# A change to a kernel

A Trainium2 kernel in raw Bass. Each change is traced through the code before it is run; then its result is given, and at the end why.

## The inputs

From the reference program:

~~~python
D_MODEL = 1024
BATCH = 1
SEQ = 512
DEPTH = 2
CTX_LEN = 256
GRID_W = 64
HEAD_DIM = 64
N_HEADS_A = (D_MODEL // 2) // HEAD_DIM
N_KV_A = N_HEADS_A // 4
GQA_GROUP = N_HEADS_A // N_KV_A
WINDOW = 128
BLOCK = 128
BAND = BLOCK + 2 * WINDOW
CONV_CH = D_MODEL // 4
CONV_W = 3
DIFF_DIM = 32
N_HEADS_C = (D_MODEL // 4) // (2 * DIFF_DIM)
N_EXPERTS = 16
EXPERT_FF = D_MODEL
CAPACITY_FACTOR = 2
ROPE_THETA = 10000.0
EPS = 1e-6
NEG_INF = -1e30
A_Q = N_HEADS_A * HEAD_DIM
A_KV = N_KV_A * HEAD_DIM
C_QK = N_HEADS_C * 2 * DIFF_DIM
C_V = N_HEADS_C * 2 * DIFF_DIM
PROJ_SPLITS = (A_Q, A_KV, A_KV, CONV_CH, CONV_CH, CONV_CH, C_QK, C_QK, C_V)
PROJ_DIM = A_Q + 2 * A_KV + 3 * CONV_CH + 2 * C_QK + C_V
MIX_DIM = A_Q + CONV_CH + C_V
kernel_name = 'hybrid_parallel_heads_ec_moe_dit'
_drawn_inputs = setup_inputs
def setup_inputs(seed: int = 0) -> dict:
    key = jax.random.key(seed)
    ks = jax.random.split(key, 20)
    D = D_MODEL
    f32 = jnp.float32
    def nrm(k, shape, s):
        return jax.random.normal(k, shape, f32) * s
    return {
        'x': nrm(ks[0], (BATCH, SEQ, D), 1.0),
        'c': nrm(ks[1], (BATCH, D), 1.0),
        'ctx': nrm(ks[2], (BATCH, CTX_LEN, D), 1.0),
        'c_ctx': nrm(ks[3], (D,), 1.0),
        'w_ada': nrm(ks[4], (DEPTH, D, 6 * D), 0.5 * D ** -0.5),
        'b_ada': nrm(ks[5], (DEPTH, 6 * D), 0.02),
        'norm1': 1.0 + nrm(ks[6], (DEPTH, D), 0.02),
        'norm2': 1.0 + nrm(ks[7], (DEPTH, D), 0.02),
        'w_in': nrm(ks[8], (DEPTH, D, PROJ_DIM), D ** -0.5),
        'w_out': nrm(ks[9], (DEPTH, MIX_DIM, D), MIX_DIM ** -0.5),
        'attn_sink': nrm(ks[10], (DEPTH, N_HEADS_A), 0.5),
        'conv_w': nrm(ks[11], (DEPTH, CONV_W, CONV_CH), CONV_W ** -0.5),
        'diff_lambda': nrm(ks[12], (DEPTH, 4, DIFF_DIM), 0.1),
        'diff_subln': 1.0 + nrm(ks[13], (DEPTH, 2 * DIFF_DIM), 0.02),
        'router': nrm(ks[14], (DEPTH, D, N_EXPERTS), D ** -0.5),
        'w_gate': nrm(ks[15], (DEPTH, N_EXPERTS, D, EXPERT_FF), D ** -0.5),
        'w_up': nrm(ks[16], (DEPTH, N_EXPERTS, D, EXPERT_FF), D ** -0.5),
        'w_down': nrm(ks[17], (DEPTH, N_EXPERTS, EXPERT_FF, D), EXPERT_FF ** -0.5),
        'norm_final': 1.0 + nrm(ks[18], (D,), 0.02),
    }
def setup_inputs(seed=0):
    import zlib
    import numpy as np
    out = dict(_drawn_inputs(seed))
    spreads = {}
    factors = {'norm1': 5.367,
     'norm2': 6.235,
     'attn_sink': 8.0,
     'diff_subln': 190.915,
     'norm_final': 23.819,
     'diff_lambda': 2.739}
    for name, (base, spread) in spreads.items():
        noise = np.random.default_rng([zlib.crc32(name.encode()), seed]).standard_normal(out[name].shape)
        drawn = base * np.exp(spread * noise) if base else spread * noise
        out[name] = __import__('jax').numpy.asarray(drawn.astype(out[name].dtype))
    for name, factor in factors.items():
        out[name] = (out[name] * factor).astype(out[name].dtype)
    return out
~~~

## The kernel

This version passes the check below. Parts that the changes do not touch are left out, as marked.

~~~python
import math
from contextlib import ExitStack
import numpy as np
import concourse.bass as bass
from concourse import mybir
F32 = mybir.dt.float32
F32R = mybir.dt.float32r
BF16 = mybir.dt.bfloat16
U32 = mybir.dt.uint32
ALU = mybir.AluOpType
ACT = mybir.ActivationFunctionType
AX_X = mybir.AxisListType.X
P = 128
# ... lines 14 to 17 left out
RING = 12
SLOT = 2048
HEAD = 64
DIFF = 32
CAPACITY_FACTOR = 2
# ... lines 23 to 32 left out
        for axis in ((pos // GRID_W).astype(np.float32), (pos % GRID_W).astype(np.float32)):
# ... lines 34 to 40 left out
def by_partition(w, rows, cols=None):
# ... lines 42 to 47 left out
def small_columns(c, c_ctx, norm1, norm2, conv_w, diff_subln, b_ada, attn_sink, diff_lambda):
    rows = [a.reshape(-1, P) for a in (c, c_ctx, norm1, norm2, conv_w, np.tile(diff_subln, (1, 2)), b_ada)]
    flat = [np.broadcast_to(a.reshape(1, -1), (P, a.size)) for a in (attn_sink, diff_lambda)]
    return np.ascontiguousarray(np.concatenate([a.T for a in rows] + flat, 1))
def build_program(nc, x, ctx, w_ada, w_in, w_out, router, w_gate, w_up, w_down, norm_final, small_in, rope, out):
    DEPTH, D = w_ada.shape[0], x.shape[2]
    PROJ = 256 * w_in.shape[1]
    SEQ, CTX = x.shape[1], ctx.shape[1]
    NX, NC = SEQ // P, CTX // P
    NB = NX + NC
    T = NB * P
    KD = D // P
    NE = router.shape[3]
    F = w_gate.shape[5]
    KF = F // P
    CAPX, CAPC = CAPACITY_FACTOR * SEQ // NE, CAPACITY_FACTOR * CTX // NE
    CAP = CAPX + CAPC
# ... lines 65 to 71 left out
    UNITS_E = 12
    es = ExitStack()
    def sb(name, shape, dt=F32):
        return es.enter_context(nc.sbuf_tensor(name, shape, dt))
    def sem(name):
        return es.enter_context(nc.semaphore(name))
    res = nc.dram_tensor("residual", (T, D), F32, kind="Internal").ap()
    xnd = nc.dram_tensor("normed_rows", (T, D), F32, kind="Internal").ap()
    ring = sb("ring", [P, RING, SLOT])
    arena_at = nc.sbuf_base
    arena = sb("arena", [P, 25360])
    BIG = 7680
# ... lines 84 to 97 left out
    NPROB = 6
    prob = [area(BIG + 9984 + 769 * n, 769) for n in range(NPROB)]
# ... lines 100 to 121 left out
    xg = [area(BIG + 10240, D), area(MOE1 + 1536, D)]
# ... lines 123 to 125 left out
    work = [area(BIG + 16128, 2 * P), area(MOE1 + 4096, 2 * P)]
# ... lines 127 to 129 left out
    xs = [[area(BIG + 5120 + 8 * CAP * n, 8, CAP) for n in range(2)], [area(MOE1 + 8 * CAPX * n, 8, CAPX) for n in range(2)]]
# ... lines 131 to 133 left out
    ident = sb("ident", [P, P])
# ... lines 135 to 138 left out
    LISTS = 80
    sel = sb("sel", [P, NE])
# ... lines 141 to 149 left out
    mod = sb("mod", [P, DEPTH, 48, 2])
    acol = sb("acol", [P, DEPTH, 2, KD, 2])
# ... lines 152 to 154 left out
    nlam = sb("nlam", [P, DEPTH])
    sublc = sb("sublc", [P, DEPTH])
    stat = sb("stat", [P, 3, NB])
    smx = sb("smx", [P, 3, 8])
    rout = sb("rout", [P, DEPTH, KD, 2 * NE])
    aff = sb("aff", [P, NB, NE])
    affm = sb("affm", [P, 2, NB])
    afft = sb("afft", [P, 2, 96])
    vals = sb("vals", [LISTS, CAPX])
    idx = sb("idx", [LISTS, CAPX], U32)
    vpad = sb("vpad", [LISTS, P])
    ipad = sb("ipad", [LISTS, P])
    high = sb("high", [P, 2 * NE])
    first = sb("first", [P, NE])
    apart = sb("apart", [P, NE])
    token = sb("token", [P, NE])
    spread = sb("spread", [P, 4])
    gT = sb("gT", [P, 2, NE])
    iT = sb("iT", [CAP, NE], U32)
# ... lines 174 to 179 stand in the diff
    psum = es.enter_context(nc.psum_tensor("psum", [P, 4096], F32))
    def bank(b, n=512, off=0):
        return psum[:, b * 512 + off:b * 512 + off + n]
    units = []
# ... lines 184 to 210 left out
    free = sem("ring_free")
    landed = [sem(f"ring_landed{s}") for s in range(RING)]
# ... lines 213 to 223 left out
    def arrive(e, n):
        e.wait_ge(landed[n % RING], 16 * (n // RING + 1))
# ... lines 226 to 234 left out
    dch = sem("dve_chain")
# ... lines 236 to 240 left out
    f_in = [sem(f"final_in{t}") for t in range(NX)]
# ... lines 242 to 246 left out
    def dlink(e, ins):
        chains["d"] += 1
        ins.then_inc(dch, 1)
        e.wait_ge(dch, chains["d"])
# ... lines 251 to 254 left out
    def plink(e, ins):
        chains["p"] += 1
        ins.then_inc(pch, 1)
        e.wait_ge(pch, chains["p"])
    def nq(l):
        return NB if l < DEPTH - 1 else NX
# ... lines 261 to 263 left out
        steps = []
        for kind in "DW":
# ... lines 266 to 306 left out
    def ends(ks):
        return len(ks) > 0 and ks[-1] == KD - 1
    def conv_results(l, i):
        return sum(ends(ks) for _, _, ks in conv_plan(l)[:max(i, 0)])
    ADA_STEPS = (1, 3, 5, 7, 9, 11)
    def ada_at(l, i):
        return 4 + ADA_D + ADA_STEPS.index(i) if l == 0 and i in ADA_STEPS else None
# ... lines 314 to 319 stand in the diff
        s |= dict.fromkeys("pa pb".split(), NB - 1)
        s |= dict.fromkeys("rope ropeb".split(), NX)
        s |= dict.fromkeys("qe qde x1 ort orc oxn ot od oa lp lc lg".split(), n)
        s |= dict.fromkeys("S nm exp".split(), 16 * n)
        s |= dict.fromkeys("rc scaled T c4".split(), 8 * n)
        s |= dict.fromkeys("rl first".split(), 4 * n)
# ... lines 326 to 332 stand in the diff
                  gat=16 * NE, sc=16 * NE, sk=16 * NE if l < DEPTH - 1 else 0, yf=NE + 1,
                  gi=gates * (NE - 2))
        s |= {f"nx{j}": 16 * len(range(j + 3 * (l > 0), NB, 3)) for j in range(3)}
        s |= {f"{name}{j}": 16 * len(range(j, n, 3)) for j in range(3) for name in ("ox", "stx")}
# ... lines 337 to 340 left out
    class Layer:
        def __init__(self, l):
            self.base = {name: sum(SIGNALS[j][name] for j in range(l)) for name in stage_sem}
        def __getitem__(self, name):
            return stage_sem[name]
        def __call__(self, name, value):
            return stage_sem[name], value + self.base[name]
# ... lines 348 to 375 left out
    GATE0, UP, GATE, DOWN, DOWN_LAST = 0, 4, 8, 12, 8
# ... lines 377 to 393 left out
    def _(sp):
        def load(n):
            if n >= RING:
                sp.wait_ge(free, n - RING + 1)
# ... lines 398 to 401 left out
        for l in range(DEPTH):
            base = where[("exp", l)]
# ... lines 404 to 470 left out
    def _(pool):
# ... lines 472 to 489 left out
        plink(pool, pool.affine_select(out=sel[:], in_=sel[:], compare_op=ALU.not_equal, fill=1.0, base=0,
                                       pattern=[[-1, NE]], channel_multiplier=1))
        plink(pool, pool.affine_select(out=sel[:], in_=sel[:], compare_op=ALU.not_equal, fill=1.0, base=-32,
                                       pattern=[[-1, NE]], channel_multiplier=1))
        plink(pool, pool.affine_select(out=sel[:], in_=sel[:], compare_op=ALU.not_equal, fill=1.0, base=-64,
                                       pattern=[[-1, NE]], channel_multiplier=1))
        pool.affine_select(out=sel[:], in_=sel[:], compare_op=ALU.not_equal, fill=1.0, base=-96,
                           pattern=[[-1, NE]], channel_multiplier=1).then_inc(s_const, 1)
        for l in range(DEPTH):
            L = LS[l]
            def rows(b):
# ... lines 501 to 506 left out
            for t in range(NB):
                if t >= 3:
                    pool.wait_ge(*L("xn", t - 2))
                if t >= 3 or l == 0:
                    pool.dma_start(n_x[t % 3], rows(t)).then_inc(L[f"nx{t % 3}"], 16)
                if t == 2:
                    pool.dma_start(ropet, rope).then_inc(L["tab"], 16)
            for st in ATT[l]:
                if st.kind == "D":
                    pool.wait_ge(*L("rc", st.i + 1))
                    u = 2 * st.i
                    p0 = prob[u % NPROB][:, 0:st.keys]
                    pool.tensor_scalar(p0, p0, smx[:, 2, u % 8:u % 8 + 1], None, ALU.mult).then_inc(L["first"], 1)
            tq = nq(l) * P
            pool.wait_ge(*L("mix", 2 * nq(l)))
            pool.tensor_tensor(sqd[:, :, 0:tq], dout[:, :, 0:tq], dout[:, :, 0:tq], ALU.mult).then_inc(L["dsq"], 1)
            pool.wait_ge(*L("AV", 6 * nq(l)))
            for t in range(3):
                pool.dma_start(o_x[t % 3], rows(t)).then_inc(L[f"ox{t % 3}"], 16)
            for t in range(nq(l)):
                pool.wait_ge(*L("x1", t + 1))
                pool.dma_start(res[toks(t), :], o_x[t % 3]).then_inc(L[f"stx{t % 3}"], 16)
                pool.wait_ge(*L("oxn", t + 1))
                pool.dma_start(xnd[toks(t), :], o_n[t % 2]).then_inc(L[f"stn{t % 2}"], 16)
                if t + 3 < nq(l):
                    pool.wait_ge(*L(f"stx{t % 3}", 16 * (t // 3 + 1)))
                    pool.dma_start(o_x[t % 3], rows(t + 3)).then_inc(L[f"ox{t % 3}"], 16)
            for j in range(3):
                pool.wait_ge(*L(f"stx{j}", 16 * len(range(j, nq(l), 3))))
            for j in range(2):
                pool.wait_ge(*L(f"stn{j}", 16 * len(range(j, nq(l), 2))))
            n_tok = CAP if l < DEPTH - 1 else CAPX
            if l == DEPTH - 1:
                pool.wait_ge(*L("x1", nq(l)))
# ... lines 541 to 554 stand in the diff
            gather()
            pool.sem_inc(L["yf"], 1)
            def idle(n):
                return pool.tensor_tensor(perch[:, n, :], perch[:, 4, :], perch[:, 4, :], ALU.add)
            def add_latent():
                pool.indirect_dma_start(out=halves_of,
                                        out_offset=bass.IndirectOffsetOnAxis(ap=sidx[:, 0:1], axis=0),
                                        in_=yg[l][:, 0:512], in_offset=None, compute_op=ALU.add
                                        ).then_inc(L["sc"], 16)
            def add_context():
                pool.indirect_dma_start(out=quarters_of,
                                        out_offset=bass.IndirectOffsetOnAxis(ap=sidx[:, 1:2], axis=0),
# ... lines 567 to 570 left out
            with pool.Fori(0, NE - 2) as e:
                pool.wait_ge(*L("gat", e * 16 + 32))
                pool.wait_ge(*L("xt", e + 2))
                pool.tensor_copy(gidx[0:n_tok, :], iT[0:n_tok, bass.ds(e + 2, 1)]).then_inc(L["gi"], 1)
# ... lines 575 to 578 left out
                pool.tensor_copy(sidx[:, 0:1], jT[:, 0, bass.ds(e, 1)]).then_inc(L["gi"], 1)
                if both:
                    pool.tensor_copy(sidx[:, 1:2], jT[:, 1, bass.ds(e, 1)]).then_inc(L["gi"], 1)
# ... lines 582 to 600 left out
    def _(act):
# ... lines 602 to 608 left out
        act.activation(lam2[:], lam2[:], ACT.Exp).then_inc(s_lam, 1)
        act.wait_ge(s_const, 1)
        for l in range(DEPTH):
# ... lines 612 to 669 left out
            act.wait_ge(*L("ropeb", NX))
# ... lines 671 to 681 left out
            for i in range(len(steps) + 2):
# ... lines 683 to 690 left out
                if i >= 2:
# ... lines 692 to 700 left out
                    if i >= 4 and sums_here(l, steps[i - 4]):
                        act.wait_ge(*L("dss", 1))
                        act.activation(dms[:, 1, 0:nq(l)], dms[:, 0, 0:nq(l)], ACT.Sqrt, bias=eps[:]).then_inc(L["drt"], 1)
            act.wait_ge(s_acol, 2 * l + 2)
            for t in range(nq(l)):
                s = stream(t)
                act.wait_ge(*L("x1", t + 1))
                if t >= 2:
                    act.wait_ge(*L("ot", t - 1))
                    act.wait_ge(*L(f"stn{t % 2}", 16 * (t // 2)))
                alink(act, act.activation(o_n[t % 2], o_x[t % 3], ACT.Square, accum_out=stat[:, 0, t:t + 1]))
                act.activation(stat[:, 1, t:t + 1], stat[:, 0, t:t + 1], ACT.Sqrt, bias=eps[:], scale=1.0 / D
# ... lines 713 to 718 stand in the diff
                for k in range(4, 8):
                    ins = act.activation(o_h[t % 2][:, k, :], bank(5, P, (k - 4) * P), ACT.Identity,
                                         bias=mod[:, l, 24 + k, s:s + 1], scale=acol[:, l, 1, k, s:s + 1])
                ins.then_inc(L["oa"], 1)
                act.wait_ge(*L("lp", t + 1))
# ... lines 724 to 731 stand in the diff
            n_col = 512 if l == DEPTH - 1 else 768
            def silu(e, units_done):
                act.wait_ge(free, units_done)
                act.activation(sg[l][:, 0:n_col], psum[:, 1024:1024 + n_col], ACT.Silu).then_inc(L["silu"], 1)
            for e, _ in body_experts(act):
                silu(e, unit_no(l, e, UP) if isinstance(e, int) and e == 0
# ... lines 738 to 746 left out
    def _(pe):
        mm, tr = pe.matmul, pe.transpose
        pe.wait_ge(s_const, 1)
        pe.wait_ge(s_cs, 1)
        def ada_mm(gi, at=0):
# ... lines 752 to 756 left out
            for h in range(2):
# ... lines 758 to 767 left out
                ins.then_inc(free if gi < 4 else ada_free, 1)
# ... lines 769 to 785 left out
        for l in range(DEPTH):
            L = LS[l]
            last = l == DEPTH - 1
# ... lines 789 to 877 left out
            def scores(st):
# ... lines 879 to 890 left out
                for at, n, k0 in pieces:
                    for x in range(2):
                        s0 = scores_at(st, x) + at
                        if st.kind == "D":
                            g = 2 * st.n + x
                            rows, c = slice(32 * (g % 4), 32 * (g % 4) + 32), g // 4
                            q, key = qdT[rows, c, toks(st.b)], kd[rows, c, k0:k0 + n]
                        else:
                            rows = slice(64 * x, 64 * x + 64)
# ... lines 900 to 998 left out
            def second_gates():
                pe.wait_ge(*L("x1", nq(l) - 1))
                for k in range(KD):
                    r0, c0 = 64 * (k // 4), (k % 4) * P
                    ins = mm(psum[r0:r0 + CAPX, c0:c0 + P], mod[:, l, 40 + k, 0:1].broadcast_to([P, CAPX]),
                             ident[:], start=True, stop=True)
                if not last:
                    for k in range(KD):
                        r0, c0 = 32 * (k // 2), 512 + (k % 2) * P
# ... lines 1008 to 1014 left out
            def mixed_rows(t, ks):
                for k in ks:
# ... lines 1017 to 1021 left out
                    if t == nq(l) - 1 and k % 2 == 1:
                        ins.then_inc(free, 1)
                if t < nq(l) - 1 and ks[-1] == KD - 1:
                    ins.then_inc(L["po"], 1)
            def turned_rows(t):
                pe.wait_ge(*L("oxn", t + 1))
                if t == 0:
                    pe.wait_ge(*L("gxe", 1 if last else 2))
                else:
                    pe.wait_ge(*L("od", t))
                    pe.wait_ge(*L("oa", t))
                for k in range(KD):
                    ins = tr(bank(4, P, k * P), o_n[t % 2][:, k * P:(k + 1) * P], ident[:])
                ins.then_inc(L["ot"], 1)
# ... lines 1036 to 1041 stand in the diff
                        ins = mm(psum[32 * j:32 * j + 32, 3584 + P * (t % 2):3584 + P * (t % 2) + P],
                                 rout[:, l, 4 * r + j, :], o_h[t % 2][:, 4 * r + j, :], start=r == 0, stop=r == 1)
# ... lines 1044 to 1050 stand in the diff
                        pe.wait_ge(*L("x1", i - 1))
                    mixed_rows(i, range(0, 4))
                else:
# ... lines 1054 to 1059 stand in the diff
                    logit_parts(i - 1)
                if i < nq(l):
# ... lines 1062 to 1077 stand in the diff
            def turn_rows(e):
                pe.wait_ge(*L("gat", e * 16 + 16))
                rows = CAPX if last else CAP
                for k in range(KD):
                    ins = tr(bank(0, rows, k * P), xg[l][0:rows, k * P:(k + 1) * P], ident[0:rows, 0:rows])
                ins.then_inc(L["xt"], 1)
            def product(e, m0, b, lhs, lhs_c, between=None):
                for q in range(4):
                    if q == 2 and between:
                        between(e)
                    m = base + m0 + q
                    if last:
                        weights, sem_of, value = long_place(UNITS_E * e + m0 + q)
                        pe.wait_ge(sem_of, value)
                    else:
                        weights = ring[:, m % RING, :]
                        pe.wait_ge(landed[m % RING], e * 16 + 16 * (m // RING + 1))
                    for kk in range(2):
                        k = 2 * q + kk
                        w = weights[:, kk * D:(kk + 1) * D]
                        if last:
                            for n in range(2):
                                ins = mm(psum[64 * n:64 * n + 64, b * 512:(b + 1) * 512], lhs(k),
                                         w[:, n * 512:(n + 1) * 512], start=k == 0, stop=k == KD - 1)
                        else:
                            for n in range(2):
                                for g in range(2):
                                    r0 = 64 * n + 32 * g
                                    ins = mm(psum[r0:r0 + 32, b * 512:(b + 1) * 512], lhs(k)[:, 32 * g:32 * g + 32],
                                             w[:, n * 512:(n + 1) * 512], start=k == 0, stop=k == KD - 1)
                            for j in range(4):
                                ins = mm(psum[32 * j:32 * j + 32, (b + 1) * 512:(b + 1) * 512 + 256], lhs_c(k),
                                         w[:, j * 256:(j + 1) * 256], start=k == 0, stop=k == KD - 1)
                    ins.then_inc(free, 1)
            def turn_gated(e):
                pe.wait_ge(*L("he", e + 1))
                for f in range(4 if last else 6):
                    ins = tr(bank(0, P, f * P), hrow[l][:, f * P:(f + 1) * P], ident[:])
                ins.then_inc(L["th"], 1)
            def latent_in(par):
                return lambda k: xs[l][par][:, k, 0:CAPX]
            def context_in(par):
                return lambda k: xs[l][par][:, k, CAPX:CAP]
            def latent_mid(k):
# ... lines 1122 to 1133 stand in the diff
                pe.wait_ge(*L("hs", e + 1))
                product(e, DOWN, 6, latent_mid, context_mid)
            e = NE - 1
            product(e, UP, 4, latent_in(1), context_in(1))
            turn_gated(e)
            pe.wait_ge(*L("hs", e + 1))
            product(e, DOWN_LAST, 6, latent_mid, context_mid)
    @block.vector
    def _(dve):
        tt, ts, stt = dve.tensor_tensor, dve.tensor_scalar, dve.scalar_tensor_tensor
# ... lines 1144 to 1158 left out
        dve.tensor_reduce(lam2[:].rearrange("p l j -> p (l j)"), lamp[:].rearrange("p l j d -> p (l j) d"),
                          axis=AX_X, op=ALU.add).then_inc(s_lamx, 1)
# ... lines 1161 to 1163 left out
        def ada_row(gi, b=0):
# ... lines 1165 to 1167 left out
            if gi < 4:
                dve.wait_ge(free, where[("ada", l, g)] + 2)
# ... lines 1170 to 1172 left out
        def ada_col(gi, b=1):
# ... lines 1174 to 1177 left out
            tt(mod[:, l, 4 * g:4 * g + 4, :], modsum[:],
               bcol[:, l, 4 * g:4 * g + 4].unsqueeze(2).broadcast_to([P, 4, 2]), ALU.add).then_inc(s_col, 1)
            if g in (3, 9):
                which = 0 if g == 3 else 1
                dve.wait_ge(s_col, gi + 1)
                c0 = 8 if g == 3 else 32
                n0 = 16 + 16 * which + 8 * l
                stt(acol[:, l, which], mod[:, l, c0:c0 + 8, :], 1.0,
                    pack[:, n0:n0 + 8].unsqueeze(2).broadcast_to([P, 8, 2]), ALU.add, ALU.mult).then_inc(s_acol, 1)
        def normed(l, t):
# ... lines 1188 to 1192 left out
            ts(n_n[t % 2], n_x[t % 3], stat[:, 2, t:t + 1], None, ALU.mult).then_inc(L["xn"], 1)
# ... lines 1194 to 1209 left out
        for l in range(DEPTH):
            L = LS[l]
            last = l == DEPTH - 1
# ... lines 1213 to 1252 left out
            for i in range(NB + 1):
# ... lines 1254 to 1257 left out
                if i < NX:
# ... lines 1259 to 1264 left out
                    dve.wait_ge(*(L("ropeb", t) if t else L("rope", NX)))
# ... lines 1266 to 1269 left out
                    tt(rq[t % 2], rq[t % 2], rtmp, ALU.add).then_inc(L["ropeb"], 1)
# ... lines 1271 to 1275 left out
            for col in (0, PADX - 1, PADX, PADX + PADC - 1):
                ins = dve.memset(upad[:, :, col:col + 1], 0.0)
            steps = ATT[l]
            def maximum(st, x):
                u = 2 * st.i + x
                dve.wait_ge(*L("S", u + 1))
# ... lines 1282 to 1287 stand in the diff
                if sums_here(l, st):
                    dve.tensor_copy(dms[:, 0, 0:nq(l)].rearrange("p t c h -> p (t c h)"),
                                    psum[:, a0 + 256:a0 + 256 + 4 * nq(l)]).then_inc(L["dss"], 1)
                if gain_chunk(l, st):
                    t, cc = gain_chunk(l, st)
                    stt(hT[:, 6 + cc, toks(t)], dout[:, cc, toks(t)], sublc[:, l:l + 1], psum[:, a0 + P:a0 + 2 * P],
                        ALU.mult, ALU.mult).then_inc(L["dnorm"], 1)
                dve.tensor_copy((dout[:, st.n // 2, :] if st.kind == "D" else mixc(st.n))[:, toks(st.b)],
                                psum[:, a0:a0 + P]).then_inc(L["mix"], 1)
# ... lines 1297 to 1318 left out
            for i in range(len(steps) + 4):
# ... lines 1320 to 1324 left out
                if ada_at(l, i - 1):
                    ada_row(ada_at(l, i - 1), 7)
                if i >= 4 and steps[i - 4].kind == "W":
                    mixed(steps[i - 4])
# ... lines 1329 to 1361 stand in the diff
                    taps(j, part, i - 1)
# ... lines 1363 to 1368 stand in the diff
                s = stream(t)
                dve.wait_ge(*done_o(l, t))
# ... lines 1371 to 1378 stand in the diff
                for k in range(4):
# ... lines 1380 to 1437 stand in the diff
                dve.wait_ge(*L("xt", e + 1))
                for s, a, b in parts:
                    ins = tt(xs[l][par][:, :, a:b], turned[:, :, a:b],
                             acol[:, l, 1, :, s:s + 1].broadcast_to([P, 8, b - a]), ALU.mult)
                ins.then_inc(L["xm"], 1)
                dve.wait_ge(*L("xm", e + 1))
                for s, a, b in parts:
                    ins = tt(xs[l][par][:, :, a:b], xs[l][par][:, :, a:b],
                             mod[:, l, 24:32, s:s + 1].broadcast_to([P, 8, b - a]), ALU.add)
                ins.then_inc(L["xs"], 1)
            def gated(e, units_done):
                dve.wait_ge(free, units_done)
                dve.wait_ge(*L("silu", e + 1))
                tt(hrow[l][:, 0:n_col], psum[:, 2048:2048 + n_col], sg[l][:, 0:n_col], ALU.mult).then_inc(L["he"], 1)
# ... lines 1452 to 1455 left out
            def rows_out(e, units_done):
                dve.wait_ge(*L("yf", e + 1))
                dve.tensor_copy(gcur[:, 0:n_set], gT[:, 0:n_set, e] if isinstance(e, int)
                                else gT[:, 0:n_set, bass.ds(e, 1)]).then_inc(L["gc"], 1)
                dve.wait_ge(*L("gc", e + 1))
                dve.wait_ge(free, units_done)
                if isinstance(e, int) and e == 0:
                    dve.wait_ge(*L("g2e", 1))
                ins = stt(yg[l][:, 0:512], bank(6), gcur[:, 0:1], g2row[l][:, 0:512], ALU.mult, ALU.mult)
# ... lines 1465 to 1471 stand in the diff
                rows_in(e + 1, 1 - par)
                gated(e, unit_no(l, e, UP + 4))
                hidden_out(e)
            e = NE - 1
            rows_out(e - 1, unit_no(l, e, DOWN + 4 - UNITS_E))
            gated(e, unit_no(l, e, UP + 4))
# ... lines 1478 to 1481 left out
        for t in range(NX):
            dve.wait_ge(f_rms, t + 1)
            dlink(dve, dve.reciprocal(stat[:, 2, t:t + 1], stat[:, 1, t:t + 1]))
            stt(f_x[t], f_x[t], stat[:, 2, t:t + 1], fgain, ALU.mult, ALU.mult).then_inc(f_out, 1)
# ... lines 1486 to 1508 left out
~~~

## The check

Each version is built for the chip and then run in the instruction-level simulator with its race detector on. The run must end, and the outputs must be finite and agree with the reference within bounds. A version can fail by a data race, a semaphore race, a deadlock, NaN or inf, wrong values, a read of memory that it has not written, or a refusal by the build. The simulator fills memory that was never written with NaN and refuses most reads of bytes that still belong to an earlier tile.

## Change 1, to the kernel above

~~~diff
--- before.py
+++ after.py
@@ -174,6 +174,7 @@
     jT = sb("jT", [P, 2, NE], U32)
     gcur = sb("gcur", [P, 2])
     gidx = sb("gidx", [CAP, 1], U32)
+    cidx = sb("cidx", [CAPC, 1], U32)
     sidx = sb("sidx", [P, 2], U32)
     rootx = sb("rootx", [P, 1])
     perch = sb("perch", [1, 5, 2])
@@ -314,6 +315,10 @@
     def reader_before(l, i):
         mine = set(ATT[l][i].pt)
         return max([st.pair + 1 for st in ATT[l][:i] if mine & set(st.pt)], default=0)
+    def list_groups(l):
+        latents = (0, NX, (0, 32), CAPX)
+        return [latents, (NX, NB, (64,), CAPC)] if l < DEPTH - 1 else [latents]
+    LISTS_AT, MERGED_AT = 3840, 256
     def signals(l):
         n = nq(l)
         s = dict.fromkeys("xn rt nt hd ha kvc ta ke vdc tb kde".split(), NB)
@@ -326,7 +331,9 @@
         s |= dict.fromkeys("AV mix".split(), 6 * n)
         s |= dict(dnorm=2 * n)
         s |= dict(cm=6 if l < DEPTH - 1 else 3, cx=3, ce=conv_results(l, 99))
-        s |= dict.fromkeys("dsq dss drt dsr asub aexp aff aT pad rows ri".split(), 1)
+        s |= dict.fromkeys("dsq dss drt dsr li".split(), 1)
+        s |= dict.fromkeys("asub aexp aff aT pad rows ri".split(), len(list_groups(l)))
+        s |= dict(gl=16, xtl=1, xsl=1) if l < DEPTH - 1 else dict(gl=0, xtl=0, xsl=0)
         s |= dict.fromkeys("xt xm xs gc silu he th hs yg".split(), NE)
         gates = 3 if l < DEPTH - 1 else 2
         s |= dict(tab=16, gx=gates, gxe=gates - 1, g2e=1, po=n - 1,
@@ -541,14 +548,24 @@
                 pool.dma_start(fgain, norm_final.rearrange("(a n) -> a n", a=1).broadcast_to([P, D])
                                ).then_inc(s_nf, 16)
             pool.wait_ge(*L("ri", 1))
-            plink(pool, pool.tensor_copy(gidx[0:n_tok, :], iT[0:n_tok, 0:1]))
+            plink(pool, pool.tensor_copy(gidx[0:CAPX, :], iT[0:CAPX, 0:1]))
             halves_of = res.rearrange("t (h n) -> (t h) n", h=2)
             quarters_of = res.rearrange("t (j n) -> (t j) n", j=4)
             def gather():
                 pool.indirect_dma_start(out=xg[l][0:n_tok, :], out_offset=None, in_=xnd,
                                         in_offset=bass.IndirectOffsetOnAxis(ap=gidx[0:n_tok, 0:1], axis=0)
                                         ).then_inc(L["gat"], 16)
-            gather()
+            if l < DEPTH - 1:
+                pool.indirect_dma_start(out=xg[l][0:CAPX, :], out_offset=None, in_=xnd,
+                                        in_offset=bass.IndirectOffsetOnAxis(ap=gidx[0:CAPX, 0:1], axis=0)
+                                        ).then_inc(L["gl"], 16)
+                pool.wait_ge(*L("ri", 2))
+                pool.indirect_dma_start(out=xg[l][CAPX:CAP, :], out_offset=None, in_=xnd,
+                                        in_offset=bass.IndirectOffsetOnAxis(ap=cidx[:, 0:1], axis=0)
+                                        ).then_inc(L["gat"], 16)
+                pool.wait_ge(*L("gl", 16))
+            else:
+                gather()
             pool.wait_ge(*L("gat", 16))
             pool.wait_ge(*L("xt", 1))
             plink(pool, pool.tensor_copy(gidx[0:n_tok, :], iT[0:n_tok, 1:2]))
@@ -713,6 +730,9 @@
                                ).then_inc(L["ort"], 1)
                 act.wait_ge(*L("orc", t + 1))
                 act.activation(o_n[t % 2], o_x[t % 3], ACT.Copy, scale=stat[:, 2, t:t + 1]).then_inc(L["oxn"], 1)
+                if t == NX:
+                    act.wait_ge(*L("asub", 1))
+                    act.activation(aff[:, 0:NX, :], aff[:, 0:NX, :], ACT.Exp).then_inc(L["aexp"], 1)
                 act.wait_ge(*L("ot", t + 1))
                 if t >= 2:
                     act.wait_ge(*L("lg", t - 1))
@@ -724,8 +744,9 @@
                 if t >= 2:
                     act.wait_ge(*L("lg", t - 1))
                 act.activation(lgpart[t % 2], bank(7, P, P * (t % 2)), ACT.Copy).then_inc(L["lc"], 1)
-            act.wait_ge(*L("asub", 1))
-            act.activation(aff[:, 0:nq(l), :], aff[:, 0:nq(l), :], ACT.Exp).then_inc(L["aexp"], 1)
+            b0, b1 = list_groups(l)[-1][0:2]
+            act.wait_ge(*L("asub", len(list_groups(l))))
+            act.activation(aff[:, b0:b1, :], aff[:, b0:b1, :], ACT.Exp).then_inc(L["aexp"], 1)
             act.wait_ge(*L("gx", 2 if l == DEPTH - 1 else 3))
             n_col = 512 if l == DEPTH - 1 else 768
             act.activation(g2row[l][:, 0:n_col], psum[:, 0:n_col], ACT.Copy).then_inc(L["g2e"], 1)
@@ -1036,6 +1057,8 @@
             def logit_parts(t):
                 if t == 0:
                     pe.wait_ge(*L("gxe", 1 if last else 2))
+                if t == NX:
+                    pe.wait_ge(*L("li", 1))
                 for r in range(2):
                     pe.wait_ge(*L("oa" if r else "od", t + 1))
                     for j in range(4):
@@ -1044,7 +1067,22 @@
                 ins.then_inc(L["lp"], 1)
             def logits(t):
                 pe.wait_ge(*L("lc", t + 1))
+                if t == NX:
+                    pe.wait_ge(*L("asub", 1))
                 mm(bank(6, NE, t * NE), lgpart[t % 2], sel[:], start=True, stop=True).then_inc(L["lg"], 1)
+            def turn_lists(g):
+                rows = list_groups(l)[g][2][-1] + NE
+                pe.wait_ge(*L("aff", g + 1))
+                for b in range(2):
+                    ins = tr(psum[0:rows, LISTS_AT + b * P:LISTS_AT + (b + 1) * P], afft[:, b, 0:rows], ident[:])
+                ins.then_inc(L["aT"], 1)
+            def slots_across(g):
+                pe.wait_ge(*L("pad", g + 1))
+                for r0 in list_groups(l)[g][2]:
+                    b, off = (5, 0) if r0 == 64 else (7 - r0 // 32, MERGED_AT)
+                    mm(bank(b, NE, off), vpad[r0:r0 + NE, :], sel[r0:r0 + NE, :], start=True, stop=True)
+                    ins = mm(bank(b, NE, off + NE), ipad[r0:r0 + NE, :], sel[r0:r0 + NE, :], start=True, stop=True)
+                ins.then_inc(L["rows"], 1)
             for i in range(nq(l) + 1):
                 if i < nq(l):
                     if i >= 2:
@@ -1054,6 +1092,8 @@
                     second_gates()
                 if i >= 1:
                     turned_rows(i - 1)
+                if i == NX + 1:
+                    turn_lists(0)
                 if i < nq(l):
                     mixed_rows(i, range(4, 6))
                 if i >= 1:
@@ -1062,16 +1102,12 @@
                     mixed_rows(i, range(6, 8))
                 if i >= 1:
                     logits(i - 1)
-            NR = 48 if last else LISTS
-            pe.wait_ge(*L("aff", 1))
-            for b in range(2):
-                ins = tr(psum[0:NR, 3584 + b * P:3584 + (b + 1) * P], afft[:, b, 0:NR], ident[:])
-            ins.then_inc(L["aT"], 1)
-            pe.wait_ge(*L("pad", 1))
-            for n, r0 in enumerate((0, 32) if last else (0, 32, 64)):
-                mm(bank(7 - n, NE), vpad[r0:r0 + NE, :], sel[r0:r0 + NE, :], start=True, stop=True)
-                ins = mm(bank(7 - n, NE, NE), ipad[r0:r0 + NE, :], sel[r0:r0 + NE, :], start=True, stop=True)
-            ins.then_inc(L["rows"], 1)
+            if last:
+                turn_lists(0)
+                slots_across(0)
+            else:
+                slots_across(0)
+                turn_lists(1)
             pe.wait_ge(*L("ri", 1))
             pe.wait_ge(*L("g2e", 1))
             base = where[("exp", l)]
@@ -1122,12 +1158,53 @@
                 return hTs[l][:, k % 4, 64 * (k // 4):64 * (k // 4) + 64]
             def context_mid(k):
                 return hTs[l][:, 4 + k % 2, 32 * (k // 2):32 * (k // 2) + 32]
-            turn_rows(0)
-            pe.wait_ge(*L("xs", 1))
-            product(0, GATE0, 2, latent_in(0), context_in(0))
+            def part_of_first(m0, b, latents, at_last=None):
+                for q in range(4):
+                    if q == 3 and at_last:
+                        at_last()
+                    m = base + m0 + q
+                    weights = ring[:, m % RING, :]
+                    pe.wait_ge(landed[m % RING], 16 * (m // RING + 1))
+                    for kk in range(2):
+                        k = 2 * q + kk
+                        w = weights[:, kk * D:(kk + 1) * D]
+                        for j in range(4):
+                            r0, n, g = 32 * j, j // 2, j % 2
+                            if latents:
+                                ins = mm(psum[r0:r0 + 32, b * 512:(b + 1) * 512], latent_in(0)(k)[:, 32 * g:32 * g + 32],
+                                         w[:, n * 512:(n + 1) * 512], start=k == 0, stop=k == KD - 1)
+                            else:
+                                ins = mm(psum[r0:r0 + 32, (b + 1) * 512:(b + 1) * 512 + 256], context_in(0)(k),
+                                         w[:, j * 256:(j + 1) * 256], start=k == 0, stop=k == KD - 1)
+                    if not latents:
+                        ins.then_inc(free, 1)
+            def turn_context():
+                pe.wait_ge(*L("gat", 16))
+                for k in range(KD):
+                    ins = tr(bank(0, CAPC, k * P + CAPX), xg[l][CAPX:CAP, k * P:(k + 1) * P], ident[CAPX:CAP, CAPX:CAP])
+                ins.then_inc(L["xt"], 1)
+            if last:
+                turn_rows(0)
+                pe.wait_ge(*L("xs", 1))
+                product(0, GATE0, 2, latent_in(0), context_in(0))
+            else:
+                pe.wait_ge(*L("gl", 16))
+                for k in range(KD):
+                    ins = tr(bank(0, CAPX, k * P), xg[l][0:CAPX, k * P:(k + 1) * P], ident[0:CAPX, 0:CAPX])
+                ins.then_inc(L["xtl"], 1)
+                pe.wait_ge(*L("x1", nq(l)))
+                pe.wait_ge(*L("xsl", 1))
+                part_of_first(GATE0, 2, True, lambda: slots_across(1))
+                part_of_first(UP, 4, True, turn_context)
+                pe.wait_ge(*L("xs", 1))
+                pe.wait_ge(*L("ri", 2))
+                part_of_first(GATE0, 2, False)
+                turn_rows(1)
+                part_of_first(UP, 4, False)
             for e, par in body_experts(pe, written_out=True):
-                turn_rows(e + 1)
-                product(e, UP, 4, latent_in(par), context_in(par))
+                if e or last:
+                    turn_rows(e + 1)
+                    product(e, UP, 4, latent_in(par), context_in(par))
                 pe.wait_ge(*L("xs", e + 2))
                 pe.wait_ge(*L("silu", e + 1))
                 product(e, GATE, 2, latent_in(1 - par), context_in(1 - par), turn_gated)
@@ -1282,6 +1359,8 @@
                 s0 = scores_at(st, x)
                 dve.tensor_reduce(smx[:, 0, u % 8:u % 8 + 1], psum[:, s0:s0 + st.width], axis=AX_X, op=ALU.max,
                                   negate=True).then_inc(L["nm"], 1)
+            def weights(st):
+                return [prob[(2 * st.i + x) % NPROB][:, 0:st.keys] for x in range(2)]
             def mixed(st):
                 dve.wait_ge(*L("AV", st.pair + 1))
                 a0 = values_at(st)
@@ -1329,33 +1408,29 @@
                 if i >= 6 and sums_here(l, steps[i - 6]):
                     dve.wait_ge(*L("drt", 1))
                     dve.reciprocal(dms[:, 2, 0:nq(l)], dms[:, 1, 0:nq(l)]).then_inc(L["dsr"], 1)
-                if i < len(steps):
-                    maximum(steps[i], 0)
                 if 1 <= i <= len(steps):
                     st = steps[i - 1]
                     u = 2 * st.i % 8
+                    p0, p1 = weights(st)
                     dve.wait_ge(*L("exp", 2 * st.i + 2))
                     dve.reciprocal(smx[:, 2, u:u + 2], smx[:, 1, u:u + 2]).then_inc(L["rc"], 1)
+                    dve.wait_ge(*L("rc", st.i + 1))
+                    if st.kind == "D":
+                        r = smx[:, 2, u + 1:u + 2]
+                        tt(r, r, nlam[:, l:l + 1], ALU.mult).then_inc(L["rl"], 1)
+                    else:
+                        ts(p0, p0, smx[:, 2, u:u + 1], None, ALU.mult)
+                        ts(p1, p1, smx[:, 2, u + 1:u + 2], None, ALU.mult).then_inc(L["scaled"], 1)
                 if i < len(steps):
+                    maximum(steps[i], 0)
                     maximum(steps[i], 1)
                 if 1 <= i <= len(steps) and steps[i - 1].kind == "D":
                     st = steps[i - 1]
                     u = 2 * st.i % 8
-                    dve.wait_ge(*L("rc", st.i + 1))
-                    r = smx[:, 2, u + 1:u + 2]
-                    tt(r, r, nlam[:, l:l + 1], ALU.mult).then_inc(L["rl"], 1)
-                if 1 <= i <= len(steps):
-                    st = steps[i - 1]
-                    u, v = 2 * st.i % 8, 2 * st.i % NPROB
-                    p0, p1 = prob[v][:, 0:st.keys], prob[v + 1][:, 0:st.keys]
-                    if st.kind == "D":
-                        dve.wait_ge(*L("rl", st.i + 1))
-                        dve.wait_ge(*L("first", st.i + 1))
-                        stt(p0, p1, smx[:, 2, u + 1:u + 2], p0, ALU.mult, ALU.add).then_inc(L["scaled"], 1)
-                    else:
-                        dve.wait_ge(*L("rc", st.i + 1))
-                        ts(p0, p0, smx[:, 2, u:u + 1], None, ALU.mult)
-                        ts(p1, p1, smx[:, 2, u + 1:u + 2], None, ALU.mult).then_inc(L["scaled"], 1)
+                    p0, p1 = weights(st)
+                    dve.wait_ge(*L("rl", st.i + 1))
+                    dve.wait_ge(*L("first", st.i + 1))
+                    stt(p0, p1, smx[:, 2, u + 1:u + 2], p0, ALU.mult, ALU.add).then_inc(L["scaled"], 1)
                 if i >= 3 and i - 3 < len(steps) and steps[i - 3].closes and steps[i - 3].kind == "D":
                     mixed(steps[i - 3])
                 if ends(ks) and j // 2 == 1:
@@ -1363,6 +1438,75 @@
             for r in range(1 if last else 2):
                 dve.wait_ge(*L("gx", r + 1))
                 dve.tensor_copy(g1row[r], bank(4 + 2 * r, D)).then_inc(L["gxe"], 1)
+            def per_block(col, b0, b1):
+                return affm[:, col, b0:b1].unsqueeze(2).broadcast_to([P, b1 - b0, NE])
+            def shifted(g):
+                b0, b1 = list_groups(l)[g][0:2]
+                lgt = bank(6, (b1 - b0) * NE, b0 * NE).rearrange("p (b e) -> p b e", e=NE)
+                dve.wait_ge(*L("lg", b1))
+                dlink(dve, dve.tensor_reduce(affm[:, 0, b0:b1], lgt, axis=AX_X, op=ALU.max))
+                tt(aff[:, b0:b1, :], lgt, per_block(0, b0, b1), ALU.subtract).then_inc(L["asub"], 1)
+            def affinities(g):
+                b0, b1 = list_groups(l)[g][0:2]
+                dve.wait_ge(*L("aexp", g + 1))
+                dlink(dve, dve.tensor_reduce(affm[:, 0, b0:b1], aff[:, b0:b1, :], axis=AX_X, op=ALU.add))
+                dlink(dve, dve.reciprocal(affm[:, 1, b0:b1], affm[:, 0, b0:b1]))
+                for b in range(b0, b1, 2):
+                    ins = tt(afft[:, :, 16 * b:16 * b + NE], aff[:, b:b + 2, :],
+                             affm[:, 1, b:b + 2].unsqueeze(2).broadcast_to([P, 2, NE]), ALU.mult)
+                ins.then_inc(L["aff"], 1)
+            def list_rows(g):
+                rows = list_groups(l)[g][2]
+                return slice(rows[0], rows[-1] + NE)
+            def lists_in(g):
+                rows = list_rows(g)
+                dve.wait_ge(*L("aT", g + 1))
+                ins = dve.tensor_copy(work[l][rows, 0:2 * P], psum[rows, LISTS_AT:LISTS_AT + 2 * P])
+                if g == 0:
+                    ins.then_inc(L["li"], 1)
+                    dve.wait_ge(*L("li", 1))
+                else:
+                    dlink(dve, ins)
+            def best_eight(g, r):
+                rows = list_rows(g)
+                wk = work[l][rows, 0:2 * P]
+                v8, i8 = vals[rows, 8 * r:8 * r + 8], idx[rows, 8 * r:8 * r + 8]
+                dlink(dve, dve.max(v8, wk))
+                dlink(dve, dve.max_index(i8, v8, wk))
+                if 8 * r + 8 < list_groups(l)[g][3]:
+                    dlink(dve, dve.match_replace(wk, v8, wk, -1.0))
+            def copies(ap, n):
+                return ap.unsqueeze(1).broadcast_to([NE, P // n, n])
+            def slots_out(g):
+                for pad, lists in ((vpad, vals), (ipad, idx)):
+                    if g == 0:
+                        dve.tensor_copy(pad[0:NE, :].rearrange("p (h c) -> p h c", h=2), copies(lists[0:NE, :], CAPX))
+                        ins = ts(pad[32:48, :].rearrange("p (h c) -> p h c", h=2), copies(lists[32:48, ::-1], CAPX),
+                                 float(2 * P) if pad is ipad else 0.0, None, ALU.add)
+                    else:
+                        ins = dve.tensor_copy(pad[64:80, :].rearrange("p (h c) -> p h c", h=4),
+                                              copies(lists[64:80, 0:CAPC], CAPC))
+                ins.then_inc(L["pad"], 1)
+            low_v, low_i = [bank(7, NE, MERGED_AT + n * NE) for n in (0, 1)]
+            ctx_v, ctx_i = [bank(5, NE, n * NE) for n in (0, 1)]
+            def latents_merged():
+                dve.wait_ge(*L("rows", 1))
+                dlink(dve, dve.tensor_copy(high[:], bank(6, 2 * NE, MERGED_AT)))
+                tt(first[:], low_v, high[:, 0:NE], ALU.is_ge)
+                dlink(dve, tt(apart[:], low_i, high[:, NE:2 * NE], ALU.subtract))
+                dlink(dve, tt(apart[:], apart[:], first[:], ALU.mult))
+                dlink(dve, tt(token[:], high[:, NE:2 * NE], apart[:], ALU.add))
+                dve.tensor_copy(iT[0:CAPX, :], token[0:CAPX, :]).then_inc(L["ri"], 1)
+                tt(gT[:, 0, :], low_v, high[:, 0:NE], ALU.max)
+                ts(jT[:, 0, :], token[:], spread[:, 0:1], spread[:, 1:2], ALU.mult, ALU.add)
+                dve.wait_ge(*L("ri", 1))
+            def context_placed():
+                dve.wait_ge(*L("rows", 2))
+                ts(cidx[:], ctx_i[0:CAPC, 0:1], float(SEQ), None, ALU.add)
+                ts(iT[CAPX:CAP, :], ctx_i[CAPX:CAP, :], float(SEQ), None, ALU.add).then_inc(L["ri"], 1)
+                dve.tensor_copy(gT[:, 1, :], ctx_v)
+                ts(jT[:, 1, :], ctx_i, spread[:, 2:3], spread[:, 3:4], ALU.mult, ALU.add)
+                dve.wait_ge(*L("ri", 2))
             n_col = 512 if last else 768
             dve.wait_ge(*L("gxe", 1 if last else 2))
             for t in range(nq(l)):
@@ -1371,8 +1515,16 @@
                 dve.wait_ge(*L(f"ox{t % 3}", 16 * (t // 3 + 1)))
                 dlink(dve, tt(o_t, bank(2 * (t % 2), D), g1row[s], ALU.mult))
                 tt(o_x[t % 3], o_x[t % 3], o_t, ALU.add).then_inc(L["x1"], 1)
+                if t == NX:
+                    shifted(0)
+                if t == NX + 1:
+                    best_eight(0, 4)
                 dve.wait_ge(*L("ort", t + 1))
                 dve.reciprocal(stat[:, 2, t:t + 1], stat[:, 1, t:t + 1]).then_inc(L["orc"], 1)
+                if t == NX:
+                    affinities(0)
+                if t == NX + 1:
+                    best_eight(0, 5)
                 dve.wait_ge(*L("ot", t + 1))
                 if t >= 2:
                     dve.wait_ge(*L("lg", t - 1))
@@ -1380,58 +1532,22 @@
                     ins = ts(o_h[t % 2][:, k, :], bank(4, P, k * P), acol[:, l, 1, k, s:s + 1],
                              mod[:, l, 24 + k, s:s + 1], ALU.mult, ALU.add)
                 ins.then_inc(L["od"], 1)
-            nb = nq(l)
-            lgt = bank(6, nb * NE).rearrange("p (b e) -> p b e", e=NE)
-            av = aff[:, 0:nb, :]
-            def per_block(col):
-                return affm[:, col, 0:nb].unsqueeze(2).broadcast_to([P, nb, NE])
-            dve.wait_ge(*L("lg", nb))
-            dlink(dve, dve.tensor_reduce(affm[:, 0, 0:nb], lgt, axis=AX_X, op=ALU.max))
-            tt(av, lgt, per_block(0), ALU.subtract).then_inc(L["asub"], 1)
-            dve.wait_ge(*L("aexp", 1))
-            dlink(dve, dve.tensor_reduce(affm[:, 0, 0:nb], av, axis=AX_X, op=ALU.add))
-            dlink(dve, dve.reciprocal(affm[:, 1, 0:nb], affm[:, 0, 0:nb]))
-            for n in range(2 if last else 3):
-                ins = tt(afft[:, :, 32 * n:32 * n + NE], aff[:, 2 * n:2 * n + 2, :],
-                         affm[:, 1, 2 * n:2 * n + 2].unsqueeze(2).broadcast_to([P, 2, NE]), ALU.mult)
-            ins.then_inc(L["aff"], 1)
-            NR = 48 if last else LISTS
-            wk = work[l][0:NR, 0:2 * P]
-            dve.wait_ge(*L("aT", 1))
-            dlink(dve, dve.tensor_copy(wk, psum[0:NR, 3584:3584 + 2 * P]))
-            for r in range(CAPX // 8):
-                v8, i8 = vals[0:NR, 8 * r:8 * r + 8], idx[0:NR, 8 * r:8 * r + 8]
-                dlink(dve, dve.max(v8, wk))
-                dlink(dve, dve.max_index(i8, v8, wk))
-                dlink(dve, dve.match_replace(wk, v8, wk, -1.0))
-            def copies(ap, n):
-                return ap.unsqueeze(1).broadcast_to([NE, P // n, n])
-            for pad, lists in ((vpad, vals), (ipad, idx)):
-                dve.tensor_copy(pad[0:NE, :].rearrange("p (h c) -> p h c", h=2), copies(lists[0:NE, :], CAPX))
-                ins = ts(pad[32:48, :].rearrange("p (h c) -> p h c", h=2), copies(lists[32:48, ::-1], CAPX),
-                         float(2 * P) if pad is ipad else 0.0, None, ALU.add)
-                if not last:
-                    ins = dve.tensor_copy(pad[64:80, :].rearrange("p (h c) -> p h c", h=4),
-                                          copies(lists[64:80, 0:CAPC], CAPC))
-            ins.then_inc(L["pad"], 1)
+                if t == NX:
+                    lists_in(0)
+                    for r in range(4):
+                        best_eight(0, r)
+                if t == NX + 1:
+                    best_eight(0, 6)
+                    best_eight(0, 7)
+            if last:
+                shifted(0)
+                affinities(0)
+                lists_in(0)
+                for r in range(CAPX // 8):
+                    best_eight(0, r)
+            slots_out(0)
+            latents_merged()
             n_set = 1 if last else 2
-            dve.wait_ge(*L("rows", 1))
-            low_v, low_i, ctx_v, ctx_i = [bank(b, NE, n * NE) for b in (7, 5) for n in (0, 1)]
-            dlink(dve, dve.tensor_copy(high[:], bank(6, 2 * NE)))
-            tt(first[:], low_v, high[:, 0:NE], ALU.is_ge)
-            dlink(dve, tt(apart[:], low_i, high[:, NE:2 * NE], ALU.subtract))
-            dlink(dve, tt(apart[:], apart[:], first[:], ALU.mult))
-            dlink(dve, tt(token[:], high[:, NE:2 * NE], apart[:], ALU.add))
-            ins = dve.tensor_copy(iT[0:CAPX, :], token[0:CAPX, :])
-            if not last:
-                ins = ts(iT[CAPX:CAP, :], ctx_i[CAPX:CAP, :], float(SEQ), None, ALU.add)
-            ins.then_inc(L["ri"], 1)
-            tt(gT[:, 0, :], low_v, high[:, 0:NE], ALU.max)
-            ts(jT[:, 0, :], token[:], spread[:, 0:1], spread[:, 1:2], ALU.mult, ALU.add)
-            if not last:
-                dve.tensor_copy(gT[:, 1, :], ctx_v)
-                ts(jT[:, 1, :], ctx_i, spread[:, 2:3], spread[:, 3:4], ALU.mult, ALU.add)
-            dve.wait_ge(*L("ri", 1))
             parts = [(0, 0, CAPX)] if last else [(0, 0, CAPX), (1, CAPX, CAP)]
             turned = psum[:, 0:1024].rearrange("p (k m) -> p k m", k=8)
             def rows_in(e, par):
@@ -1465,7 +1581,32 @@
                 if not last:
                     ins = stt(yg[l][:, 512:768], bank(7, 256), gcur[:, 1:2], g2row[l][:, 512:768], ALU.mult, ALU.mult)
                 ins.then_inc(L["yg"], 1)
-            rows_in(0, 0)
+            def first_latents():
+                c0 = xs[l][0][:, :, 0:CAPX]
+                dve.wait_ge(*L("xtl", 1))
+                dlink(dve, tt(c0, turned[:, :, 0:CAPX], acol[:, l, 1, :, 0:1].broadcast_to([P, 8, CAPX]), ALU.mult))
+                tt(c0, c0, mod[:, l, 24:32, 0:1].broadcast_to([P, 8, CAPX]), ALU.add).then_inc(L["xsl"], 1)
+            def first_context():
+                c1 = xs[l][0][:, :, CAPX:CAP]
+                dve.wait_ge(*L("xt", 1))
+                tt(c1, turned[:, :, CAPX:CAP], acol[:, l, 1, :, 1:2].broadcast_to([P, 8, CAPC]), ALU.mult
+                   ).then_inc(L["xm"], 1)
+                dve.wait_ge(*L("xm", 1))
+                tt(c1, c1, mod[:, l, 24:32, 1:2].broadcast_to([P, 8, CAPC]), ALU.add).then_inc(L["xs"], 1)
+            if last:
+                rows_in(0, 0)
+            else:
+                shifted(1)
+                affinities(1)
+                lists_in(1)
+                best_eight(1, 0)
+                best_eight(1, 1)
+                first_latents()
+                best_eight(1, 2)
+                best_eight(1, 3)
+                slots_out(1)
+                context_placed()
+                first_context()
             for e, par in body_experts(dve):
                 if not (isinstance(e, int) and e == 0):
                     rows_out(e - 1, unit_no(l, e, DOWN + 4 - UNITS_E))
~~~

### Trace

1. The hunks, in order.
   - New `cidx` [32,1] U32.
   - `list_groups`: group 0 is blocks 0..3, rows 0/32; group 1 is blocks 4..5, row 64.
   - Counts: `li`=1; `asub aexp aff aT pad rows ri` = 2 in layer 0 and 1 in the last; new `gl`, `xtl`, `xsl`.
   - Pool: layer 0's first gather is split into latent rows (`gl`) and context rows (`gat`).
   - ACT: an early Exp of aff[0:4] at t=4, and the tail Exp over the last group.
   - PE: waits in `logit_parts`/`logits`; `turn_lists` (bank 7, columns 256..511); `slots_across` (banks 7, 6 at 256; bank 5 at 0); expert 0 in latent and context passes.
   - DVE: attention reorder; list work inside the t loop; split first rows.

2. Sizes: CAPX=2·512/16=64, CAPC=32, CAP=96, NX=4, nq(0)=6, nq(1)=4. In layer 1 t never reaches 4, so every `t == NX` branch is idle there. `LISTS_AT`=3840 is bank 7 column 256; logit parts use bank 7 columns 0..255.

3. Attention reorder: can DVE hang waiting `exp` 2·st.i+2 before `maximum(steps[i],0)`? The old order had this wait before `maximum(steps[i],1)`, and of the maxima, exps of step i-1 need only those from trip i-1. For D, `rc` is waited, then column u+1 is scaled (`rl`), while Pool reads column u. The `stt` still waits `rl` and `first`. Slots (2i+x)%6 equal the old v, v+1. For W, both products follow `rc`. Nothing is lost.

4. Deadlock around t=4. DVE: x1=5, then `shifted(0)` waits lg=4. PE issues logits(3) in trip i=4, needing lc=4, from ACT's trip t=3. No circle. DVE then gives asub=1 and orc=5. ACT gives oxn=5, waits asub=1, gives aexp=1. DVE `affinities(0)` gives aff=1, then waits ot=5. PE in trip i=5 does turned_rows(4) (od, oa at 4), giving ot=5; then `turn_lists(0)` on aff=1 gives aT=1. DVE gives od=5, then `lists_in(0)` gives li=1; logit_parts(4) waits li=1. Trip t=5 runs only arithmetic between x1=6 and orc=6. It closes.

5. Bank 7 in that window: may `turn_lists(0)` meet ACT's read of parts 3? logits(3) on PE waited lc=4 earlier. May logit_parts(4) meet DVE's list read? `pe.wait_ge(*L("li", 1))` holds it. ACT reads parts 4 only after lp=5, itself after li. Bank 6: DVE reads columns 0..63 in `shifted(0)`; logits(4) waits asub=1, carried by the second reader.

6. After the loop: `slots_across(0)` waits pad=1 and writes banks 7 and 6 at 256. ACT's read of bank 7 ended at lc=6, which logits(5) waited. DVE's group 0 list copy precedes pad. Then `turn_lists(1)` overwrites bank 7 256..511, where `low_v`/`low_i` lie and are read after ri=1. Its wait is aff=2; `affinities(1)` stands behind `latents_merged` on DVE, whose queue the Trainium skill calls strict FIFO. Group 0's zero regions hold no open sum then.

7. Chain to the second group: ACT's aexp=2 needs asub=2 (DVE `shifted(1)`, lg=6), then g2e. PE gives aT=2 on aff=2, then waits ri=1 and g2e. Pool gathers on ri=1, giving gl=16. PE transposes 64 rows into banks 0..1, whose earlier readers ended at x1=5 and g2e. DVE, after `best_eight(1,1)`, waits xtl=1 and gives xsl=1. PE waits x1=6 before bank 2. It reaches q=3 and waits pad=2, which DVE gives after rounds 2, 3 without needing PE. rows=2, `context_placed` gives ri=2, Pool gathers context to gat=16, `turn_context` gives xt=1, xs=1 follows. No circle.

8. Bank 5: ri=2 is raised before `gT[:, 1, :]` and `jT[:, 1, :]` read `ctx_v`/`ctx_i`. Can the UP context product overwrite them? PE also waits xs=1, raised by a later DVE instruction of the same queue, so those reads are over. `slots_across(1)` itself writes bank 5 after oa=6 was waited in logit_parts(5).

9. Accumulation: latents go to bank 2 or 4, four quadrants, start at k=0 once each; contexts to bank 3 or 5. The Trainium skill (PSUM) says a first matmul clears bits per bank × quadrant, so interleaved transposes in 0..1 and slots in 5 clear nothing open. Bank 5's slots end before its context sum starts.

10. Ring: the latent pass leaves `free` alone, holding units base..base+7 of 12 slots. Unit base+7 needs free ≥ base-4, already reached. The context pass increments `free` for 0..3, then 4..7, the old order. Silu and `gated` therefore see both passes done. `turn_rows(1)` between them uses banks 0..1 after xs=1; gat=32 follows xt=1.

11. Body: `if e or last` skips the repeated work at integer 0. `body_experts` is left out; elsewhere a nonzero e may be a register expression, whose truth value cannot be read here. For trip 0, xt=2 and free totals match what the skipped calls gave.

12. Indices: `cidx` takes ctx_i[0:32, 0:1]+512, written before the `ri`-bearing instruction; Pool waits ri=2. iT[64:96] takes the same list, since vpad repeats it every 32. `gidx[0:96]` is first read whole after its refill from iT column 1, after ri=2. xg rows 64..95 and ident[64:96,64:96] share a start partition; output columns k·128+64 match `turned[:, :, 64:96]`. Dropping the last match_replace alters no kept value.

13. Memory: `work[0]` at BIG+16128..16383 is now live during trips 4 and 5, beside o_x, o_n, o_h. Those areas are in left-out lines. It is apart from xg (BIG+10240..11263) and xs (BIG+5120..6655), live beside it later. `cidx` adds 4 bytes a partition; the total cannot be formed.

14. Weighing: no fault follows from the printed lines. The riskiest access is `turn_lists(1)` over the merged rows in bank 7, closed by `pe.wait_ge(*L("aff", g + 1))`. The remaining doubt is the unseen placement of `work[0]` and the truth test on e. The forecast is a pass.

Verdict before the run: it passes the check (chance of passing: 82 in 100).

### Result

The version passed the check. It also gave the right result on a Trainium2 chip.

## Why change 1 passed

A near version failed with a data race:

~~~text
PsumBankConflict: PSUM bank conflict (core 0): PE WRITE(psum) and the earlier DVE READ(psum) both use PSUM bank 7, partitions 0-31, and nothing orders them: the earlier instruction is DVE instruction #547 and engine PE is only synchronized with DVE instructions through #546.
Prior Instruction I-12286 : DVE TensorCopy wait:S[aT]>=1 out=[dt.float32@arena_set+23808:[[25360, 48], [1, 256]]] in=[dt.float32@psum_set+3840:[[4096, 48], [1, 256]]]  update:S[dve_chain]++1
[cut]
~~~

From that version to this one:

~~~diff
--- before.py
+++ after.py
@@ -332,5 +332,5 @@
         s |= dict(dnorm=2 * n)
         s |= dict(cm=6 if l < DEPTH - 1 else 3, cx=3, ce=conv_results(l, 99))
-        s |= dict.fromkeys("dsq dss drt dsr".split(), 1)
+        s |= dict.fromkeys("dsq dss drt dsr li".split(), 1)
         s |= dict.fromkeys("asub aexp aff aT pad rows ri".split(), len(list_groups(l)))
         s |= dict(gl=16, xtl=1, xsl=1) if l < DEPTH - 1 else dict(gl=0, xtl=0, xsl=0)
@@ -1058,4 +1058,6 @@
                 if t == 0:
                     pe.wait_ge(*L("gxe", 1 if last else 2))
+                if t == NX:
+                    pe.wait_ge(*L("li", 1))
                 for r in range(2):
                     pe.wait_ge(*L("oa" if r else "od", t + 1))
@@ -1066,4 +1068,6 @@
             def logits(t):
                 pe.wait_ge(*L("lc", t + 1))
+                if t == NX:
+                    pe.wait_ge(*L("asub", 1))
                 mm(bank(6, NE, t * NE), lgpart[t % 2], sel[:], start=True, stop=True).then_inc(L["lg"], 1)
             def turn_lists(g):
@@ -1458,5 +1462,10 @@
                 rows = list_rows(g)
                 dve.wait_ge(*L("aT", g + 1))
-                dlink(dve, dve.tensor_copy(work[l][rows, 0:2 * P], psum[rows, LISTS_AT:LISTS_AT + 2 * P]))
+                ins = dve.tensor_copy(work[l][rows, 0:2 * P], psum[rows, LISTS_AT:LISTS_AT + 2 * P])
+                if g == 0:
+                    ins.then_inc(L["li"], 1)
+                    dve.wait_ge(*L("li", 1))
+                else:
+                    dlink(dve, ins)
             def best_eight(g, r):
                 rows = list_rows(g)
~~~

In layer 0 the list work of the latents now runs inside the row loop, and the lists share PSUM bank 7 with the logit partials. `LISTS_AT` is 3840, which is column 256 of bank 7; `logit_parts` writes columns 0 to 255 of it. At t=4, DVE raises `od`=5 and then `lists_in(0)` copies the lists out. `logit_parts(4)` waits for `od`=5 and `oa`=5, and neither covers that later copy.

The near version lacked `li`. Its message names the DVE copy #547, reading psum+3840 into arena+23808 on 48 partitions, with PE synchronized only through #546. That is likely the last `o_h` instruction, which raises `od`. The PE write is likely a matmul of `logit_parts(4)`, since the message does not name it.

The columns are disjoint, but the Trainium skill's page on PSUM says that two engines in one bank × quadrant collide at any address, and the message applies the same rule. Here the copy increments `li` and PE runs `pe.wait_ge(*L("li", 1))` under `if t == NX`, so the copy is complete first.

The new `asub` wait in `logits` guards bank 6, but `turn_lists(0)` already waited for `aff`=1 earlier in that PE trip, after the same reads. Later, `turn_lists(1)` overwrites the merged rows only after `aff`=2.

The trace in hindsight. Step 5 decided it: it found the DVE list read against `logit_parts(4)` and closed it with `li`. Step 14 nevertheless ranked `turn_lists(1)` as the riskiest.

Step 4, "Trip t=5 runs only arithmetic between x1=6 and orc=6": the wait for `ort`=6 also stands there; ACT meets it from `x1`=6, so no circle forms. Step 6, "low_v/low_i lie and are read after ri=1": only `low_v` is; `low_i` is read once, before it. Step 12, "since vpad repeats it every 32": `ctx_i` comes from `ipad`, which repeats likewise.

Steps 11 and 13 rested on left-out lines, `body_experts` and the areas beside `work[0]`. The pass settles both for this check, and the chip's right result was obtained separately.

To carry over. When work on one half of a PSUM bank is moved into a loop where another engine writes the other half in the same quadrants, check for a wait that covers the moved read, on it or on a later compute instruction or drain of its engine; a signal raised just before that read does not cover it, and disjoint columns do not help.
